# A change to a kernel

A Trainium2 kernel in raw Bass. Each change is traced through the code before it is run; then its result is given, and at the end why.

## The inputs

From the reference program:

~~~python
D_MODEL = 1024
BATCH = 1
SEQ = 512
DEPTH = 1
D_MIX = D_MODEL
D_A = D_MIX // 2
D_B = D_MIX - D_A
CHUNK = 128
H_A = 4
HD_A = D_A // H_A
H_B = 4
HD_B = D_B // H_B
CONV_W = 31
D_FF = 4 * D_MODEL
IN_COLS = 2 * D_A + 2 * D_B
EPS = 1e-6
HEAD_DIM = 64
DSA_HEADS = 8
DIFF_HEADS = 4
DIFF_DIM = 64
IDX_HEADS = 8
IDX_DIM = 64
TOPK_MAX = 256
D_FF_2 = 4 * D_MODEL
ROPE_THETA = 10000.0
Q_BLOCK = 128
NEG = -1e30
DSA_W = DSA_HEADS * HEAD_DIM
DIFF_W = DIFF_HEADS * 2 * DIFF_DIM
MIX_W = DSA_W + DIFF_W
IN_SIZES = (DSA_W, DSA_W, DSA_W,
            IDX_HEADS * IDX_DIM, IDX_DIM, IDX_HEADS,
            DIFF_W, DIFF_W, DIFF_W)
IN_COLS_2 = int(sum(IN_SIZES))
SPLIT_POINTS = tuple(int(v) for v in np.cumsum(IN_SIZES)[:-1])
f32 = jnp.float32
_drawn_inputs = setup_inputs
def setup_inputs(seed=0):
    out = dict(first_inputs(seed))
    for name, value in second_inputs(seed + 1).items():
        if name != "x":
            out[name + "_2"] = value
    return out
def setup_inputs(seed=0):
    import zlib
    import numpy as np
    out = dict(_drawn_inputs(seed))
    spreads = {}
    factors = {'sgu_ln_g': 9.54,
     'sgu_ln_b': 23.607,
     'conv_ln_b': 3.391,
     'g_post_mix_2': 3.989,
     'g_pre_mlp_2': 12.617,
     'g_post_mlp_2': 45.136,
     'g_diff_sub_2': 12.129,
     'lambda_q1_2': 43.528,
     'lambda_k1_2': 200.0,
     'lambda_q2_2': 2.781,
     'sgu_b': 3.059}
    for name, (base, spread) in spreads.items():
        noise = np.random.default_rng([zlib.crc32(name.encode()), seed]).standard_normal(out[name].shape)
        drawn = base * np.exp(spread * noise) if base else spread * noise
        out[name] = __import__('jax').numpy.asarray(drawn.astype(out[name].dtype))
    for name, factor in factors.items():
        out[name] = (out[name] * factor).astype(out[name].dtype)
    return out
~~~

## The kernel

This version passes the check below. Parts that the changes do not touch are left out, as marked.

~~~python
from contextlib import ExitStack
import math
import numpy as np
import concourse.bass as bass
from concourse import mybir
F32 = mybir.dt.float32
F32R = mybir.dt.float32r
ALU = mybir.AluOpType
ACT = mybir.ActivationFunctionType
P = 128
D = 1024
S = 512
KT = D // P
TB = S // P
FF = 4 * D
FT = FF // P
FH = FT // 2
TAPS = 31
# ... lines 19 to 28 left out
ATT_SCALE = 64 ** -0.5
SLOTS = 4
WARM_MIDDLE, WARM_END = 4, 1
POOL_TILES = 2
C_GLU = 0
C_V = C_GLU + 8
C_U = C_V + 4
C_OUT1 = C_U + 4
# ... lines 37 to 48 left out
E_V, E_U, E_OUT1 = 8, 12, 16
# ... lines 50 to 83 left out
ROW_LNG, ROW_LNB, ROW_BS, ROW_LAM = 0, S, 2 * S, 3 * S
NROWS = 3 * S + 4 * HD
def build(nc, a):
    ctx = ExitStack()
    with ctx:
# ... lines 89 to 91 left out
        def at(name, shape, dt, offset):
# ... lines 93 to 97 left out
        def sem(name):
            return ctx.enter_context(nc.semaphore(name))
        x = sb("x", [P, KT, S])
        xh = sb("xh", [P, KT, S], F32R)
        xl = sb("xl", [P, KT, S], F32R)
        raw = [sb(f"raw{i}", [P, 1024]) for i in range(SLOTS)]
# ... lines 104 to 109 left out
        ident = sb("ident", [P, P])
        ones = sb("ones", [P, P])
# ... lines 112 to 114 left out
        eps = sb("eps", [P, 1])
        cols = sb("cols", [P, NCOLS])
        rb = sb("rb", [P, S])
        ss = sb("ss", [P, S])
        sq = [sb(f"sq{i}", [P, S]) for i in range(2)]
# ... lines 120 to 125 left out
        tmb = [sb(f"tmb{i}", [P, S]) for i in range(4)]
# ... lines 127 to 131 left out
        soft = sb("soft", [P, 32])
# ... lines 133 to 136 left out
        ug = at("ug", [P, 4, S], F32, uh_at + half)
        vg = at("vg", [P, TB, 512], F32, uh_at + half + 8192)
        conv_a = at("conv_a", [P, 2, S], F32, ul_at + half)
        conv_o = at("conv_o", [P, 2, S], F32, ul_at + half + 4096)
        cm = at("cm", [P, 2, S], F32, ul_at + half + 8192)
        sguw = at("sguw", [P, 4, P], F32, ul_at + half + 12288)
        rows = at("rows", [P, NROWS], F32, behind)
# ... lines 144 to 152 left out
        probs4 = at("probs4", [P, 4, S], F32, ul_at + 24576)
        rb2 = at("rb2", [P, S], F32, ul_at + 24576)
        ym = at("ym", [P, KT, S], F32, uh_at + 8192)
        y = at("y", [P, KT, S], F32, behind)
        work = at("work", [P, TB, S], F32, behind)
        ki = at("ki", [P, S], F32, behind + 8192)
        cosr = at("cosr", [P, S], F32, behind + 10240)
        sinr = at("sinr", [P, S], F32, behind + 12288)
        probs5 = at("probs5", [P, S], F32, behind + 8192)
        probs6 = at("probs6", [P, S], F32, behind + 14336)
        probs = [probs4[:, i] for i in range(4)] + [probs5[:], probs6[:]]
        pT = [tmp[3], tmb[2]]
        relus = [sq[0], sq[1], tmb[2], tmp[3]]
        kept = [tmb[0], tmb[1], rb, ss]
# ... lines 167 to 172 stand in the diff
        raw_loaded = [sem(f"raw_loaded{i}") for i in range(SLOTS)]
        high_ready, split_ready, chunk_done = sem("high_ready"), sem("split_ready"), sem("chunk_done")
        slot_open = sem("slot_open")
        half_high, half_split = sem("half_high"), sem("half_split")
        consts_ready, table_loaded, sguw_masked = sem("consts_ready"), sem("table_loaded"), sem("sguw_masked")
# ... lines 178 to 183 stand in the diff
        centered, cm_ready, head_sq, silu_ready = (
            sem("centered"), sem("cm_ready"), sem("head_sq"), sem("silu_ready"))
        u_ready, v_stats, v_std, v_factor, v_normed, v_gained, v_done = (
            sem("u_ready"), sem("v_stats"), sem("v_std"), sem("v_factor"), sem("v_normed"),
            sem("v_gained"), sem("v_done"))
        mixed, mix_used = sem("mixed"), sem("mix_used")
        mixa_high, mixa_low, mixb_high, mixb_low = (
            sem("mixa_high"), sem("mixa_low"), sem("mixb_high"), sem("mixb_low"))
        square_ready, uh_ready, ul_ready = sem("square_ready"), sem("uh_ready"), sem("ul_ready")
        natural_done, even_out_done = sem("natural_done"), sem("even_out_done")
        gain_ready, second_mean, lam_dots, x3_ready = (
            sem("gain_ready"), sem("second_mean"), sem("lam_dots"), sem("x3_ready"))
        tables_scaled, rope_step, rope_ready = sem("tables_scaled"), sem("rope_step"), sem("rope_ready")
        rope_moved = [sem("rope_moved_even"), sem("rope_moved_odd")]
        ki_ready, ki_moved, wi_transposed, wnat_ready = (
            sem("ki_ready"), sem("ki_moved"), sem("wi_transposed"), sem("wnat_ready"))
        logit_done, relu_out, score_step, top_step = (
            sem("logit_done"), sem("relu_out"), sem("score_step"), sem("top_step"))
        scores_done, shifted, exp_done, probs_ready, turned, pT_ready, pv_done, o_kept = (
            sem("scores_done"), sem("shifted"), sem("exp_done"), sem("probs_ready"), sem("turned"),
            sem("pT_ready"), sem("pv_done"), sem("o_kept"))
        lam_exp = sem("lam_exp")
        ym_gained, y_scaled, y_gained, x4_step = sem("ym_gained"), sem("y_scaled"), sem("y_gained"), sem("x4_step")
        result_step, pool_result, stored = sem("result_step"), sem("pool_result"), sem("stored")
        def col(name, k, n=1):
            return cols[:, COLS[name] + k:COLS[name] + k + n]
        block = ctx.enter_context(nc.Block())
        @block.sync
# ... lines 212 to 221 stand in the diff
                    sp.dma_start(raw[c][:], stream[bass.ds(i * SLOTS + c, 1), :, :].rearrange("a p n -> (a p) n")
                                 ).then_inc(raw_loaded[c], 16)
            for n in range(CHUNKS // SLOTS * SLOTS, CHUNKS):
                sp.wait_ge(split_ready, n - SLOTS + 1)
                sp.dma_start(raw[n % SLOTS][:], stream[n]).then_inc(raw_loaded[n % SLOTS], 16)
            vector_tiles = KT - POOL_TILES
            for k in range(vector_tiles):
                sp.wait_ge(result_step, 2 * (k - k % 2) + 3 + k % 2)
                sp.dma_start(a["out"][k], x[:, k]).then_inc(stored, 16)
                if k % 3 == 2:
                    j = k // 3
                    sp.wait_ge(pool_result, 2 * j + 2)
                    sp.dma_start(a["out"][vector_tiles + j], x[:, vector_tiles + j]).then_inc(stored, 16)
            sp.wait_ge(stored, 16 * KT)
        @block.gpsimd
        def _(pool):
# ... lines 238 to 291 left out
            def glu(j):
                pool.wait_ge(sig_ready, j + 1)
                pool.wait_ge(glu_ready, j)
                nc.gpsimd.tensor_tensor(gpad[:, j, PAD:], gpad[:, j, PAD:], tmb[j][:], ALU.mult).then_inc(glu_ready, 1)
            def head_low(h):
                pool.wait_ge(mixb_high, h + 1)
                nc.gpsimd.tensor_tensor(ul[:, 4 + h], tmb[2 + h % 2][:], uh[:, 4 + h].bitcast(F32), ALU.subtract
                                        ).then_inc(mixb_low, 1)
            def v_shift():
                for t in range(TB):
                    pool.wait_ge(v_gained, t + 1)
# ... lines 303 to 309 stand in the diff
                if n in after_chunk:
                    after_chunk[n]()
            last_round = (C_OUT2 + 3) // SLOTS
            split_rounds(C_FF1 // SLOTS, last_round)
            for n in range(last_round * SLOTS, last_round * SLOTS + SLOTS):
                split_chunk(n)
                if n == C_OUT2 + 3:
                    for h in range(DIFF_HEADS):
                        pool.wait_ge(xh_ready, 3 * KT + h + 1)
                        nc.gpsimd.tensor_tensor(xl[:, 4 + h], kept[h][:], xh[:, 4 + h].bitcast(F32), ALU.subtract
                                                ).then_inc(xl_ready, 1)
# ... lines 321 to 324 left out
            for k in range(1, KT):
                nc.gpsimd.tensor_tensor(ym[:, k], ym[:, k], rb[:], ALU.mult).then_inc(y_scaled, 1)
# ... lines 327 to 330 left out
            for j in range(POOL_TILES):
                k = KT - POOL_TILES + j
                nc.gpsimd.tensor_tensor(y[:, k], y[:, k], rb[:], ALU.mult).then_inc(pool_result, 1)
                pool.wait_ge(pool_result, 2 * j + 1)
                nc.gpsimd.tensor_tensor(x[:, k], x[:, k], y[:, k], ALU.add).then_inc(pool_result, 1)
        @block.tensor
        def _(pe):
            mm = nc.tensor.matmul
            def three(out, wh_, wl_, mh, ml, start, stop):
# ... lines 340 to 353 stand in the diff
                for j in range(4):
                    s = (n0 + j) % SLOTS
                    pe.wait_ge(split_ready, n0 + j + 1)
                    for t in range(TB):
                        out = bank[(b0 + t) % 4][:]
                        ts = slice(t * P, t * P + P)
                        if j == 0:
                            pe.wait_ge(evacuated, before + t + 1)
                        for kk in range(2):
                            k = 2 * j + kk
                            ws = slice(kk * 512, kk * 512 + 512)
                            mm(out, xh[:, k, ts], wh[s][:, ws], start=k == 0, stop=False)
                            mm(out, xh[:, k, ts], wl[s][:, ws], start=False, stop=False)
                            last = mm(out, xl[:, k, ts], wh[s][:, ws], start=False, stop=k == 7)
                        if j == 3 and t < 3:
                            last.then_inc(natural_done, 1)
                    last.then_inc(chunk_done, 1)
                    for stage in between[j:j + 1]:
                        stage()
            def several(n0, banks, operand, norm_at, norm, evacuated_before=None, lag=0):
                for turn in range(8 + lag * (len(banks) - 1)):
                    if turn == norm_at:
                        norm()
                    for c, b in enumerate(banks):
                        k = turn - lag * c
                        if not 0 <= k < 8:
                            continue
                        s = (n0 + c) % SLOTS
                        ks = slice(k * P, k * P + P)
                        pe.wait_ge(operand[0], operand[1] + k + 1)
                        if n0 + c == 0 and k == 0:
                            pe.wait_ge(half_split, 1)
                        if k == (4 if n0 + c == 0 else 0):
                            pe.wait_ge(split_ready, n0 + c + 1)
                        if k == 0 and evacuated_before is not None:
                            pe.wait_ge(evacuated, evacuated_before + c + 1)
                        last = three(bank[b][:], wh[s][:, ks], wl[s][:, ks], xh[:, k], xl[:, k], k == 0, k == 7)
                        if k == 7:
                            last.then_inc(chunk_done, 1)
            def norm_sums(i, src, which, ready, count, src2=None, at=0):
                if i >= 1 and at == 0:
                    pe.wait_ge(bc_used, i)
                pe.wait_ge(ready, count)
                for t in range(TB):
                    last = mm(NB[:, at + t:at + t + 1], src[:, t * P:t * P + P], inv[:, which:which + 1],
                              start=True, stop=True)
                if src2 is not None:
                    for t in range(TB):
                        last = mm(NB[:, 4 + t:5 + t], src2[:, t * P:t * P + P], inv[:, which:which + 1],
                                  start=True, stop=True)
                last.then_inc(sums_done, 1)
            def norm_sums_last(i, count):
                pe.wait_ge(bc_used, i)
                pe.wait_ge(sq_added, count - 1)
                pe.wait_ge(sq_ready, count)
                for t in range(TB):
                    mm(NB[:, t:t + 1], ss[:, t * P:t * P + P], inv[:, 0:1], start=True, stop=False)
                    last = mm(NB[:, t:t + 1], sq[1][:, t * P:t * P + P], inv[:, 0:1], start=False, stop=True)
                last.then_inc(sums_done, 1)
            def norm_spread(i):
                pe.wait_ge(diag_ready, i + 1)
                mm(NB[:], ones[:], diag[:].rearrange("p a b -> p (a b)"), start=True, stop=True).then_inc(bc_done, 1)
            def conv_center(h):
                if h:
                    pe.wait_ge(cm_ready, h)
                pe.wait_ge(conv_step, (h + 1) * TAPS)
                mm(bank[4][:], center[:], conv_a[:, h % 2], start=True, stop=False)
# ... lines 421 to 461 stand in the diff
                n = C_OUT1 + 4 * side + m
                pe.wait_ge(split_ready, n + 1)
# ... lines 464 to 471 stand in the diff
                        pe.wait_ge((mixa_low, mixb_low)[side], k + 1)
                        ws = slice(k * 256 + o * P, k * 256 + o * P + P)
                        last = three(bank[b][:], wh[n % SLOTS][:, ws], wl[n % SLOTS][:, ws],
                                     uh[:, 4 * side + k], ul[:, 4 * side + k], k == 0, k == 3)
                if ks[-1] == 3:
# ... lines 477 to 494 stand in the diff
            def feed_forward(c0, e0, down0, xl0, ul0, i, squares, together):
                for h in range(2):
                    up0 = c0 + 2 * FH * h
                    first = 0
                    if h == 0:
                        first = 1
                        several(up0, range(together), (xl_ready, xl0), 7, lambda: norm_sums(i, ss, 0, sq_added, squares),
                                evacuated_before=e0 - 4)
                        for c in range(together, 4):
                            pe.wait_ge(split_ready, up0 + c + 1)
                            pe.wait_ge(evacuated, e0 + c - 3)
                            chunk_transposed((up0 + c) % SLOTS, bank[c][:], xh, xl,
                                             halfway=(lambda: norm_spread(i)) if c == together else None)
# ... lines 508 to 513 left out
                    for c in range(4):
# ... lines 515 to 518 left out
                        chunk_transposed((dn0 + c) % SLOTS, bank[4 + o][:], uh, ul, tiles0=8 * kk,
                                         operand=(ul_ready, ul0 + h * FH + 8 * kk) if o == 0 else None,
# ... lines 521 to 534 left out
            def logits(i0):
                for i in range(i0, i0 + 4):
                    tb, h = 1 + i // HEADS, i % HEADS
                    N = (tb + 1) * P
# ... lines 539 to 559 left out
            for t in range(TB):
                last = nc.tensor.transpose(bank[6][:, t * 32:t * 32 + 32], tmp[3][64:96, t * P:t * P + P],
# ... lines 562 to 571 left out
            def scores(n):
                diff, h, tb = tile_of(n)
                N = (tb + 1) * P
# ... lines 575 to 589 left out
            def turn(n):
# ... lines 591 to 597 left out
                for j in range(tb + 1):
                    last = nc.tensor.transpose(out[:, j * P:j * P + P], probs[2 * (n % 3)][:, j * P:j * P + P], ident[:])
                last.then_inc(turned, 1)
            def values(n):
# ... lines 602 to 617 left out
                for j in range(tb + 1):
                    last = mm(out[:, tb * P:tb * P + P], v[:, j, cs], pT[n % 2][:, j * P:j * P + P],
# ... lines 620 to 625 left out
            def out2_piece(piece):
# ... lines 627 to 635 left out
                last = out2_part(o, 4 + k, n % SLOTS, bank[(2, 7)[o % 2]])
# ... lines 637 to 668 left out
            def out2(m, ks):
# ... lines 670 to 675 left out
                for o in (2 * m, 2 * m + 1):
                    if m >= 2:
                        pe.wait_ge(evacuated, E_OUT2 + 8 + o - 3)
                    for k in ks:
                        last = out2_part(o, k, n % SLOTS, bank[OUT2_BANKS[o % 4]])
# ... lines 681 to 689 left out
            norm_spread(12)
            keep_warm(WARM_MIDDLE)
            feed_forward(C_FF2, E_FF2, 16, 4 * KT, 2 * FH, 13, 6 * KT, 3)
            keep_warm(WARM_END)
            norm_sums_last(14, 7 * KT)
            keep_warm(WARM_END)
            norm_spread(14)
        @block.scalar
        def _(act):
# ... lines 699 to 705 stand in the diff
            def norm_rb(i, out, first=None):
                act.wait_ge(bc_done, i + 1)
                if first is not None:
                    act.wait_ge(*first)
                A(out[:], NB[:], ACT.Copy).then_inc(bc_used, 1)
            squares = [0]
            def square(src, scale=1.0):
                i = squares[0]
                if i >= 2:
                    act.wait_ge(sq_added, i - 1)
                A(sq[i % 2][:], src, ACT.Square, scale=scale).then_inc(sq_ready, 1)
                squares[0] += 1
            act.wait_ge(cols_loaded, 16)
            act.wait_ge(consts_ready, 11)
# ... lines 720 to 726 stand in the diff
            norm_rb(0, rb)
            def sigmoid(j):
                act.wait_ge(evacuated, 2 * j + 2)
                A(tmb[j][:], tmp[j][:], ACT.Sigmoid).then_inc(sig_ready, 1)
            def head_in(h):
                act.wait_ge(centered, h + 1)
                if h >= 2:
                    act.wait_ge(bc_used, h)
                    act.wait_ge(sums_done, h)
                A(cm[:, h % 2], bank[4][:], ACT.Copy).then_inc(cm_ready, 1)
                act.wait_ge(cm_ready, h + 1)
                if h < 2:
                    act.wait_ge(sq_added, KT)
                A(sq[h % 2][:], cm[:, h % 2], ACT.Square).then_inc(head_sq, 1)
            def head_out(h):
# ... lines 742 to 746 left out
                A(tmb[2 + h % 2][:], tmp[2 + h % 2][:], ACT.Silu, scale=col("conv_g", h), bias=col("conv_lb", h)
                  ).then_inc(silu_ready, 1)
                act.wait_ge(silu_ready, h + 1)
                A(uh[:, 4 + h], tmb[2 + h % 2][:], ACT.Copy).then_inc(mixb_high, 1)
            def u_gelu(j):
                act.wait_ge(evacuated, E_U + j + 1)
                A(ug[:, j], tmp[j % 2][:], ACT.Gelu).then_inc(u_ready, 1)
            def v_gelu(t):
                if t < 3:
                    act.wait_ge(natural_done, t + 1)
                else:
                    act.wait_ge(chunk_done, C_V + 4)
                A(vg[:, t], bank[t][:], ACT.Gelu, scale=rn1[:, t:t + 1]).then_inc(evacuated, 1)
# ... lines 760 to 786 stand in the diff
            norm_sd(3)
            head_out(2)
            head_in(3)
            norm_sd(4)
            head_out(3)
            for k in range(KT):
                act.wait_ge(evacuated, E_OUT1 + 8 + k + 1)
                A(xh[:, k], x[:, k], ACT.Copy, scale=col("norm2", k)).then_inc(xh_ready, 1)
                if k == 0:
                    act.wait_ge(sums_done, 5)
                square(x[:, k])
            norm_sd(5)
# ... lines 799 to 840 left out
            def relu(i0):
                for i in range(i0, i0 + 4):
                    N = (2 + i // HEADS) * P
# ... lines 844 to 868 left out
            def exp(n):
                diff, h, tb = tile_of(n)
                N = (tb + 1) * P
# ... lines 872 to 876 left out
            def keep_turned(n):
                diff, h, tb = tile_of(n)
                N = (tb + 1) * P
# ... lines 880 to 963 left out
        def _(dve):
            V = nc.vector
# ... lines 966 to 970 left out
            def mul(out, p, q):
                return V.tensor_tensor(out, p, q, ALU.mult)
            squares = [0]
            lows = [0]
            def add_square(acc, first):
                i = squares[0]
                dve.wait_ge(sq_ready, i + 1)
                if first:
                    V.tensor_copy(acc[:], sq[i % 2][:]).then_inc(sq_added, 1)
                else:
                    dve.wait_ge(sq_added, i)
                    V.tensor_tensor(acc[:], acc[:], sq[i % 2][:], ALU.add).then_inc(sq_added, 1)
                squares[0] += 1
            def low_part(k, src, gain):
                dve.wait_ge(xh_ready, lows[0] + 1)
                V.scalar_tensor_tensor(out=xl[:, k], in0=src, scalar=gain, in1=xh[:, k].bitcast(F32),
                                       op0=ALU.mult, op1=ALU.subtract).then_inc(xl_ready, 1)
                lows[0] += 1
# ... lines 989 to 997 left out
            def norm_diag(i, keep=None, last_squares=False):
                dve.wait_ge(sd_ready, i + 1 if i < 8 else i - 1)
                if i:
                    dve.wait_ge(diag_ready, i)
                if last_squares:
                    squares[0] += 1
                    V.reciprocal(rn[:, 0:TB], sd[:, 0:TB]).then_inc(sq_added, 1)
                    dve.wait_ge(sq_added, squares[0])
                else:
                    link(V.reciprocal(rn[:, 0:TB], sd[:, 0:TB]))
                if keep is not None:
                    link(V.tensor_copy(keep[:], rn[:, 0:TB]))
                spread(i, rn[:, 0:TB])
# ... lines 1011 to 1018 stand in the diff
                dve.wait_ge(chunk_done, C_GLU + 2 * j + 1)
                mul(gpad[:, j, PAD:], bank[(2 * j) % 4][:], rb[:]).then_inc(evacuated, 1)
            def gate(j):
                dve.wait_ge(chunk_done, C_GLU + 2 * j + 2)
                mul(tmp[j][:], bank[(2 * j + 1) % 4][:], rb[:]).then_inc(evacuated, 1)
            def glu(j):
                dve.wait_ge(sig_ready, j + 1)
                mul(gpad[:, j, PAD:], gpad[:, j, PAD:], tmb[j][:]).then_inc(glu_ready, 1)
            steps = [0]
            def conv(taps):
                for i in range(steps[0], steps[0] + taps):
# ... lines 1030 to 1047 stand in the diff
                dve.wait_ge(chunk_done, C_U + j + 1)
                dve.wait_ge(evacuated, E_U)
                if j >= 2:
                    dve.wait_ge(u_ready, j - 1)
                else:
                    dve.wait_ge(sig_ready, 4)
                mul(tmp[j % 2][:], bank[j % 4][:], rb[:]).then_inc(evacuated, 1)
            def head_scale(h):
                dve.wait_ge(bc_done, h + 2)
                if h >= 2:
                    dve.wait_ge(silu_ready, h - 1)
                mul(tmp[2 + h % 2][:], cm[:, h % 2], NB[:]).then_inc(bc_used, 1)
            def head_low(h):
                dve.wait_ge(mixb_high, h + 1)
                dve.wait_ge(mixb_low, h)
                V.tensor_tensor(ul[:, 4 + h], tmb[2 + h % 2][:], uh[:, 4 + h].bitcast(F32), ALU.subtract
                                ).then_inc(mixb_low, 1)
            def v_moments(t):
                dve.wait_ge(evacuated, E_V + t + 1)
                link(V.bn_stats(stats[:, t, 0:6], vg[:, t]))
                V.bn_aggr(mvs[:, t, 0:2], stats[:, t, 0:6]).then_inc(v_stats, 1)
            def v_factors():
                dve.wait_ge(v_std, 1)
                link(V.reciprocal(mvs[:, :, 3:4], mvs[:, :, 2:3]))
                link(mul(mvs[:, :, 5:6], mvs[:, :, 0:1], mvs[:, :, 3:4]))
                V.tensor_scalar(mvs[:, :, 4:5], mvs[:, :, 5:6], -1.0, None, ALU.mult).then_inc(v_factor, 1)
            def v_gain(t):
                dve.wait_ge(v_normed, t + 1)
                mul(vg[:, t], vg[:, t], rows[:, ROW_LNG:ROW_LNG + S]).then_inc(v_gained, 1)
            def gated(h):
                dve.wait_ge(mixed, h + 1)
                dve.wait_ge(u_ready, h + 1)
                if h >= 2:
                    dve.wait_ge(mixa_low, h - 1)
                mul(tmb[h % 2][:], bank[5 + h % 2][:], ug[:, h]).then_inc(mix_used, 1)
            def gated_low(h):
                dve.wait_ge(mixa_high, h + 1)
                V.tensor_tensor(ul[:, h], tmb[h % 2][:], uh[:, h].bitcast(F32), ALU.subtract).then_inc(mixa_low, 1)
            def out1(k, side):
                dve.wait_ge(chunk_done, C_OUT1 + 4 * side + k // 2 + 1)
                if side:
                    dve.wait_ge(evacuated, E_OUT1 + KT)
                b = (0, 1, 2, 3, 5, 6, 2, 3)[k] if side else k % 4
# ... lines 1091 to 1161 stand in the diff
            def x1_low(k):
                low_part(k, x[:, k], col("norm2", k))
            for k in range(4):
                out1(k, 1)
            x1_low(0)
            x1_low(1)
            add_square(ss, True)
            out1(4, 1)
            out1(5, 1)
            add_square(ss, False)
            for k in range(2, 6):
                x1_low(k)
                add_square(ss, False)
# ... lines 1175 to 1276 left out
            def index_scores(i0):
                for i in range(i0, i0 + 4):
                    tb, h = 1 + i // HEADS, i % HEADS
                    N = (tb + 1) * P
                    dve.wait_ge(relu_out, i + 1)
                    w = wnat[:, tb, h:h + 1]
                    if h == 0:
                        dve.wait_ge(wnat_ready, 1)
                        ins = V.tensor_scalar(work[:, tb, 0:N], relus[i % 4][:, 0:N], w, None, ALU.mult)
                    else:
                        dve.wait_ge(score_step, i)
                        ins = V.scalar_tensor_tensor(out=work[:, tb, 0:N], in0=relus[i % 4][:, 0:N], scalar=w,
# ... lines 1289 to 1294 left out
            def top(rounds):
                for _ in range(rounds):
                    for q in range(3):
                        N = (q + 2) * P
# ... lines 1299 to 1301 left out
                    for q in range(3):
                        N = (q + 2) * P
# ... lines 1304 to 1329 left out
            def shift(n):
                diff, h, tb = tile_of(n)
                N = (tb + 1) * P
# ... lines 1333 to 1335 left out
                for e in range(2 if diff else 1):
# ... lines 1337 to 1339 left out
                    V.tensor_tensor_reduce(out=probs[slot][:, 0:N], in0=bank[4 + i % 2][:, 0:N], in1=m,
                                           scale=-ATT_SCALE, scalar=3e38, op0=ALU.add, op1=ALU.min,
                                           accum_out=soft[:, slot:slot + 1]).then_inc(shifted, 1)
            def normalise(n):
                diff, h, tb = tile_of(n)
                N = (tb + 1) * P
# ... lines 1346 to 1388 left out
            for c, steps in enumerate(STEPS_AFTER):
# ... lines 1390 to 1402 left out
                if c == 6:
                    dve.wait_ge(top_step, marks[0])
                    for tb in range(1, TB):
                        N = (tb + 1) * P
# ... lines 1407 to 1454 left out
def kernel(**inputs):
# ... lines 1456 to 1474 left out
    u, v, val, gate = (w_in[:, 512 * i:512 * i + 512] for i in range(4))
    glu = np.stack([tiles(val, P), tiles(gate, P)], axis=1).reshape(8, P, 1024)
    w2 = f["w_in_2"][0]
    at = np.cumsum([0, 512, 512, 512, 512, 64, 8, 512, 512, 512])
# ... lines 1479 to 1489 left out
    rows = [f["sgu_ln_g"], f["sgu_ln_b"], f["sgu_b"], f["lambda_q1_2"], f["lambda_k1_2"], f["lambda_q2_2"],
# ... lines 1491 to 1511 left out
~~~

## The check

Each version is built for the chip and then run in the instruction-level simulator with its race detector on. The run must end, and the outputs must be finite and agree with the reference within bounds. A version can fail by a data race, a semaphore race, a deadlock, NaN or inf, wrong values, a read of memory that it has not written, or a refusal by the build. The simulator fills memory that was never written with NaN and refuses most reads of bytes that still belong to an earlier tile.

## Change 1, to the kernel above

~~~diff
--- before.py
+++ after.py
@@ -167,6 +167,9 @@
         assert behind + 16384 <= nc.sbuf_usable_end, (behind + 16384, nc.sbuf_usable_end)
         bank = [ctx.enter_context(nc.psum_tensor(f"bank{i}", [P, S], F32)) for i in range(8)]
         NB = bank[7]
+        xg_bank = [bank[4], bank[5]]
+        sq_bank = [bank[6], bank[3]]
+        conv_acc = [bank[5], bank[6]]
         x_loaded = [sem(f"x_loaded{k}") for k in range(KT)]
         cols_loaded, rows_loaded, sguw_loaded, tables_loaded = (
             sem("cols_loaded"), sem("rows_loaded"), sem("sguw_loaded"), sem("tables_loaded"))
@@ -178,6 +181,7 @@
         sums_done, sd_ready, diag_ready, bc_done, bc_used = (
             sem("sums_done"), sem("sd_ready"), sem("diag_ready"), sem("bc_done"), sem("bc_used"))
         xh_ready, xl_ready, sq_ready, sq_added = sem("xh_ready"), sem("xl_ready"), sem("sq_ready"), sem("sq_added")
+        xg_ready = sem("xg_ready")
         evacuated, down_out = sem("evacuated"), sem("down_out")
         dve_chain = sem("dve_chain")
         sig_ready, glu_ready, conv_step = sem("sig_ready"), sem("glu_ready"), sem("conv_step")
@@ -212,10 +216,11 @@
         def _(sp):
             stream = a["wstream"]
             for k in range(KT):
-                for c in {0: (0,), 2: (1,), 7: (2,)}.get(k, ()):
+                for c in {0: (0,), 2: (1,)}.get(k, ()):
                     sp.dma_start(raw[c][:], stream[c]).then_inc(raw_loaded[c], 16)
                 sp.dma_start(x[:, k], a["xT"][k]).then_inc(x_loaded[k], 16)
-            sp.dma_start(raw[3][:], stream[3]).then_inc(raw_loaded[3], 16)
+            for c in (2, 3):
+                sp.dma_start(raw[c][:], stream[c]).then_inc(raw_loaded[c], 16)
             with sp.Fori(1, CHUNKS // SLOTS) as i:
                 for c in range(SLOTS):
                     sp.wait_ge(split_ready, i * SLOTS + (c - SLOTS + 1))
@@ -303,7 +308,7 @@
                     nc.gpsimd.tensor_tensor(vg[:, t], vg[:, t], rows[:, ROW_LNB:ROW_LNB + S], ALU.add
                                             ).then_inc(v_done, 1)
             after_chunk = {C_GLU + 7: lambda: glu(1), C_V + 1: lambda: glu(2), C_U: lambda: glu(3),
-                           C_U + 2: lambda: head_low(0), C_OUT1 + 1: v_shift, C_OUT1 + 3: lambda: head_low(1),
+                           C_U + 2: lambda: head_low(0), C_OUT1: v_shift, C_OUT1 + 3: lambda: head_low(1),
                            C_OUT1 + 7: lambda: head_low(2)}
             for n in range(SLOTS, C_FF1):
                 split_chunk(n)
@@ -340,14 +345,14 @@
                 mm(out, wh_, mh, start=start, stop=False)
                 mm(out, wh_, ml, start=False, stop=False)
                 return mm(out, wl_, mh, start=False, stop=stop)
-            def chunk_transposed(s, out, mh, ml, operand=None, tiles0=0, start=True, stop=True, halfway=None):
+            def chunk_transposed(s, out, mh, ml, operand=None, tiles0=0, start=True, stop=True, halfway=None, at=3):
                 for k in range(8):
                     if operand is not None:
                         pe.wait_ge(operand[0], operand[1] + k + 1)
                     ks = slice(k * P, k * P + P)
                     last = three(out, wh[s][:, ks], wl[s][:, ks], mh[:, tiles0 + k], ml[:, tiles0 + k],
                                  start and k == 0, stop and k == 7)
-                    if k == 3 and halfway is not None:
+                    if k == at and halfway is not None:
                         halfway()
                 last.then_inc(chunk_done, 1)
             def group_natural(n0, b0, before, between=()):
@@ -421,41 +426,42 @@
                 mm(bank[4][:], center[:], conv_o[:, h % 2], start=False, stop=True).then_inc(centered, 1)
             def mix_tokens(h):
                 if h == 0:
+                    pe.wait_ge(rows_loaded, 16)
                     pe.wait_ge(sguw_masked, 1)
                     pe.wait_ge(v_done, TB)
-                if h >= 2:
-                    pe.wait_ge(mix_used, h - 1)
-                out = bank[5 + h % 2]
+                pe.wait_ge(evacuated, E_U + h + 1)
+                out = bank[h]
+                bias = rows[:, ROW_BS + h * P:ROW_BS + h * P + P].unsqueeze(1).to_broadcast([P, TB, P])
+                mm(out[:].rearrange("p (a b) -> p a b", a=TB), ident[:], bias, start=True, stop=False)
                 for c in range(TB):
-                    mm(out[:, c * P:c * P + P], vg[:, c, h * P:h * P + P], sguw[:, h], start=True, stop=False)
-                    last = mm(out[:, c * P:c * P + P], ones[0:1, :], rows[0:1, ROW_BS + h * P:ROW_BS + h * P + P],
-                              start=False, stop=True)
+                    last = mm(out[:, c * P:c * P + P], vg[:, c, h * P:h * P + P], sguw[:, h],
+                              start=False, stop=c == TB - 1)
                 last.then_inc(mixed, 1)
             def keep_warm(turns):
                 for _ in range(turns):
                     mm(bank[0][:], ones[:], mask[:], start=True, stop=True)
             pe.wait_ge(consts_ready, 11)
-            several(C_GLU, (0, 1), (xl_ready, 0), 8, lambda: norm_sums(0, ss, 0, sq_added, KT), lag=2)
-            norm_spread(0)
-            for n in range(C_GLU + 2, C_V):
+            several(C_GLU, (0, 1), (xl_ready, 0), -1, None, lag=2)
+            pe.wait_ge(split_ready, 3)
+            chunk_transposed(2, bank[2][:], xh, xl, halfway=lambda: norm_sums(0, ss, 0, sq_added, KT), at=4)
+            pe.wait_ge(split_ready, 4)
+            chunk_transposed(3, bank[3][:], xh, xl, halfway=lambda: norm_spread(0), at=1)
+            for n in range(C_GLU + 4, C_V):
                 pe.wait_ge(split_ready, n + 1)
-                if n >= 4:
-                    pe.wait_ge(evacuated, n - 3)
+                pe.wait_ge(evacuated, n - 3)
                 chunk_transposed(n % SLOTS, bank[n % 4][:], xh, xl)
-                if n == C_GLU + 7:
-                    conv_center(0)
-            group_natural(C_V, 0, E_V - 4, between=(lambda: norm_sums(1, sq[0], 1, head_sq, 1), lambda: norm_spread(1),
-                                                    lambda: None, lambda: conv_center(1)))
+            group_natural(C_V, 0, E_V - 4, between=(lambda: conv_center(0), lambda: norm_sums(1, sq[0], 1, head_sq, 1),
+                                                    lambda: norm_spread(1)))
             for m in range(4):
                 n = C_U + m
                 pe.wait_ge(split_ready, n + 1)
                 pe.wait_ge(evacuated, n - 3)
                 chunk_transposed(n % SLOTS, bank[m][:], xh, xl)
-                if m == 0:
+                if m == 1:
+                    conv_center(1)
+                if m == 2:
                     norm_sums(2, sq[1], 1, head_sq, 2)
-                if m == 1:
-                    norm_spread(2)
-            pe.wait_ge(rows_loaded, 16)
+            norm_spread(2)
             for h in range(4):
                 mix_tokens(h)
             def out1(side, m, ks):
@@ -464,8 +470,10 @@
                 for o in range(2):
                     out = 2 * m + o
                     b = (0, 1, 2, 3, 5, 6, 2, 3)[out] if side else out % 4
-                    if ks[0] == 0 and side and m == 2:
-                        pe.wait_ge(mix_used, 4)
+                    if ks[0] == 0 and not side and out < 4:
+                        pe.wait_ge(mix_used, out + 1)
+                    elif ks[0] == 0 and side and m == 2:
+                        pe.wait_ge(conv_step, 4 * TAPS)
                     elif ks[0] == 0:
                         pe.wait_ge(evacuated, E_OUT1 + (out + 5 if side else out - 3))
                     for k in ks:
@@ -477,18 +485,18 @@
                     last.then_inc(chunk_done, 1)
             for m in range(4):
                 out1(0, m, range(4))
-                if m == 0:
+                if m == 2:
                     conv_center(2)
-                if m == 1:
-                    norm_sums(3, sq[0], 1, head_sq, 3)
-                if m == 2:
-                    norm_spread(3)
+            norm_sums(3, sq[0], 1, head_sq, 3)
+            out1(1, 0, range(2))
+            norm_spread(3)
+            out1(1, 1, range(2))
+            out1(1, 0, range(2, 3))
+            out1(1, 1, range(2, 3))
             conv_center(3)
-            out1(1, 0, range(3))
+            out1(1, 2, range(3))
             norm_sums(4, sq[1], 1, head_sq, 4)
-            out1(1, 1, range(3))
             norm_spread(4)
-            out1(1, 2, range(3))
             for m in range(3):
                 out1(1, m, range(3, 4))
             out1(1, 3, range(4))
@@ -699,7 +707,7 @@
             A = nc.scalar.activation
             act.dma_start(cols[:], a["cols"]).then_inc(cols_loaded, 16)
             act.wait_ge(consts_ready, 11)
-            A(soft[:, 0:1], eps[:], ACT.Copy).then_inc(table_loaded, 1)
+            A(soft[:, 0:1], eps[:], ACT.Sqrt).then_inc(table_loaded, 1)
             def norm_sd(i):
                 act.wait_ge(sums_done, i + 1 if i < 7 else i)
                 A(sd[:, 0:TB], NB[:, 0:TB], ACT.Sqrt, bias=eps[:]).then_inc(sd_ready, 1)
@@ -720,7 +728,14 @@
             for k in range(KT):
                 act.wait_ge(x_loaded[k], 16)
                 A(xh[:, k], x[:, k], ACT.Copy, scale=col("norm1", k)).then_inc(xh_ready, 1)
-                square(x[:, k])
+                if k >= 2:
+                    act.wait_ge(xl_ready, k - 1)
+                A(xg_bank[k % 2][:], x[:, k], ACT.Copy, scale=col("norm1", k)).then_inc(xg_ready, 1)
+            for k in range(KT):
+                if k >= 2:
+                    act.wait_ge(sq_added, k - 1)
+                A(sq_bank[k % 2][:], x[:, k], ACT.Square).then_inc(sq_ready, 1)
+            squares[0] += KT
             act.dma_start(sguw[:], a["sguw"]).then_inc(sguw_loaded, 16)
             act.dma_start(rows[:], a["rows"].partition_broadcast(P)).then_inc(rows_loaded, 16)
             norm_sd(0)
@@ -760,27 +775,25 @@
             def a_high(h):
                 act.wait_ge(mix_used, h + 1)
                 A(uh[:, h], tmb[h % 2][:], ACT.Copy).then_inc(mixa_high, 1)
-            sigmoid(0)
-            sigmoid(1)
-            sigmoid(2)
+            for j in range(4):
+                sigmoid(j)
             head_in(0)
-            sigmoid(3)
             norm_sd(1)
             head_out(0)
             for t in range(TB):
                 v_gelu(t)
             act.wait_ge(v_stats, TB)
             A(mvs[:, :, 2:3], mvs[:, :, 1:2], ACT.Sqrt, bias=eps[:]).then_inc(v_std, 1)
-            head_in(1)
-            norm_sd(2)
             act.wait_ge(v_factor, 1)
             for t in range(TB):
                 A(vg[:, t], vg[:, t], ACT.Identity, scale=mvs[:, t, 3:4], bias=mvs[:, t, 4:5]).then_inc(v_normed, 1)
             u_gelu(0)
             u_gelu(1)
+            head_in(1)
+            u_gelu(2)
+            norm_sd(2)
+            u_gelu(3)
             head_out(1)
-            u_gelu(2)
-            u_gelu(3)
             for h in range(4):
                 a_high(h)
             head_in(2)
@@ -1011,8 +1024,18 @@
             dve.wait_ge(cols_loaded, 16)
             dve.wait_ge(consts_ready, 11)
             for k in range(KT):
-                low_part(k, x[:, k], col("norm1", k))
-                add_square(ss, k == 0)
+                dve.wait_ge(xh_ready, k + 1)
+                dve.wait_ge(xg_ready, k + 1)
+                V.tensor_tensor(xl[:, k], xg_bank[k % 2][:], xh[:, k].bitcast(F32), ALU.subtract).then_inc(xl_ready, 1)
+            lows[0] += KT
+            for k in range(KT):
+                dve.wait_ge(sq_ready, k + 1)
+                if k == 0:
+                    V.tensor_copy(ss[:], sq_bank[0][:]).then_inc(sq_added, 1)
+                else:
+                    dve.wait_ge(sq_added, k)
+                    V.tensor_tensor(ss[:], sq_bank[k % 2][:], ss[:], ALU.add).then_inc(sq_added, 1)
+            squares[0] += KT
             norm_diag(0, keep=rn1)
             dve.wait_ge(bc_used, 1)
             def value(j):
@@ -1030,18 +1053,20 @@
                     j, t = divmod(i, TAPS)
                     if t == 0:
                         dve.wait_ge(glu_ready, j + 1)
-                        if j >= 2:
-                            dve.wait_ge(centered, j - 1)
-                    acc = (conv_o if t % 2 else conv_a)[:, j % 2]
+                    if t == TAPS - 2 and j >= 2:
+                        dve.wait_ge(centered, j - 1)
+                    acc = conv_acc[i % 2][:]
                     src = gpad[:, j, t:t + S]
                     w = col("conv_w", j * TAPS + t)
+                    if i >= 2:
+                        dve.wait_ge(conv_step, i - 1)
                     if t == 0:
                         ins = V.tensor_scalar(acc, src, w, col("conv_b", j), ALU.mult, ALU.add)
                     elif t == 1:
                         ins = V.tensor_scalar(acc, src, w, None, ALU.mult)
                     else:
-                        dve.wait_ge(conv_step, i - 1)
-                        ins = V.scalar_tensor_tensor(out=acc, in0=src, scalar=w, in1=acc, op0=ALU.mult, op1=ALU.add)
+                        out = (conv_o if t % 2 else conv_a)[:, j % 2] if t >= TAPS - 2 else acc
+                        ins = V.scalar_tensor_tensor(out=out, in0=src, scalar=w, in1=acc, op0=ALU.mult, op1=ALU.add)
                     ins.then_inc(conv_step, 1)
                 steps[0] += taps
             def u_scale(j):
@@ -1091,71 +1116,70 @@
                 V.tensor_tensor(x[:, k], bank[b][:], x[:, k], ALU.add).then_inc(evacuated, 1)
             value(0)
             gate(0)
+            value(1)
             glu(0)
-            conv(5)
-            value(1)
-            conv(8)
+            conv(3)
             gate(1)
-            conv(2)
             conv(6)
             value(2)
+            conv(7)
+            gate(2)
+            conv(7)
+            value(3)
+            conv(7)
+            gate(3)
+            conv(1)
+            conv(18)
+            norm_diag(1)
+            conv(2)
+            head_scale(0)
             conv(8)
-            gate(2)
-            conv(2)
-            conv(6)
-            value(3)
-            conv(8)
-            gate(3)
-            conv(2)
-            conv(3)
-            norm_diag(1)
-            conv(4)
-            head_scale(0)
-            conv(2)
-            conv(14)
             dve.wait_ge(rows_loaded, 16)
             for t in range(TB):
                 v_moments(t)
-            conv(2)
+            conv(3)
             v_factors()
+            u_scale(0)
             conv(3)
-            norm_diag(2)
             for t in range(TB):
                 v_gain(t)
-            u_scale(0)
+            u_scale(1)
+            conv(3)
+            u_scale(2)
+            conv(2)
+            norm_diag(2)
             conv(4)
-            u_scale(1)
+            u_scale(3)
             head_scale(1)
-            conv(8)
-            u_scale(2)
-            conv(7)
-            u_scale(3)
-            conv(2)
+            conv(1)
             gated(0)
             gated(1)
             gated_low(0)
             gated(2)
             gated_low(1)
             gated(3)
-            conv(1)
             gated_low(2)
+            conv(2)
             gated_low(3)
-            rest = 4 * TAPS - steps[0]
-            conv(rest - 16)
             out1(0, 0)
+            conv(4)
             out1(1, 0)
-            conv(5)
-            norm_diag(3)
             conv(4)
             out1(2, 0)
+            conv(4)
             out1(3, 0)
+            conv(4)
+            out1(4, 0)
+            conv(5)
+            out1(5, 0)
+            conv(3)
+            norm_diag(3)
+            out1(6, 0)
+            conv(3)
             head_scale(2)
-            conv(5)
-            out1(4, 0)
-            out1(5, 0)
-            conv(2)
-            out1(6, 0)
             out1(7, 0)
+            conv(20)
+            assert steps[0] == 4 * TAPS
             norm_diag(4)
             head_scale(3)
             head_low(3)
~~~

### Trace

1. Hunks in order.
- Names: `xg_bank` = banks 4, 5; `sq_bank` = banks 6, 3; `conv_acc` = banks 5, 6; new semaphore `xg_ready`.
- SP: chunks 2 and 3 load after all of x.
- Pool: `v_shift` moves from after chunk C_OUT1+1 to after C_OUT1.
- PE: `chunk_transposed` gains `at`; `mix_tokens` writes `bank[h]`, with a bias matmul through `ident`; the norm, `conv_center` and `out1` orders change; side 0 waits `mix_used`, and side 1 m=2 waits `conv_step`.
- ACT: Sqrt warms the table; scaled x goes to banks 4/5 and squares to banks 6/3; sigmoid, head and gelu order changes.
- DVE: lows and square sums read those banks; conv accumulates in banks 5/6 and writes SBUF only at taps 29 and 30; the schedule is reordered.

2. Start-up, banks 4/5. ACT writes `xg_bank[k % 2]`. For k=2 it waits `xl_ready` 1, so low 0 has finished reading bank 4; for k=7 it waits 6, so low 5 has left bank 5. DVE waits `xg_ready` k+1. The subtract takes one PSUM and one SBUF input, and a VectorE instruction may take at most one tensor input from PSUM, as the Trainium skill's PSUM page states. Legal and ordered.

3. Start-up, banks 6/3. Square k=2 waits `sq_added` 1, and k=7 waits 6. Could PE's chunk 3 write `bank[3]` while square 7 is being read there? Chunk 2 calls `norm_sums(0, ss, 0, sq_added, KT)` after k=4, which waits `sq_added` 8 ahead of chunk 3 on the PE queue. This closes it. `several` with `norm_at` -1 never calls `None`, since turns start at 0. `norm_spread(0)` inside chunk 3 needs `diag_ready` 1, which depends only on `sums_done` 1.

4. Loads and pool. Slots 2 and 3 keep their own `raw_loaded` semaphores, one load each, so the later position starves nobody. `v_shift` after chunk 16 waits `v_gained` 4; the PE chunks up to C_U+3 = 15 are split by then, so the gains are reachable.

5. GLU. n=4 waits `evacuated` 1 (value 0, bank 0), n=7 waits 4 (gate 1, bank 3): right. Conv steps before `conv(18)`: 3+6+7+7+7+1 = 31. The next tap needs `glu_ready` 2, from pool after chunk 7, whose split needs nothing later. `conv_center(0)` waits 31 and is met.

6. Conv accumulator. Step i uses bank 5 if i is even, 6 if odd, and waits `conv_step` i-1, so step i-2 is complete. Trip i=2 waits 1: step 0 done. At the turn, i=31 writes bank 6, last read by i=29, with a wait of 30; i=32 writes bank 5, last read by i=30, with a wait of 31. Last, i=123 waits 122. SBUF reuse for j=2 is guarded by `dve.wait_ge(centered, j - 1)` at tap 29, before either output. in0 is SBUF and in1 PSUM: legal. The chain itself holds.

7. V/U phase for deadlock. `conv_center(1)` waits 62: 31+18+2+8+3 = 62 before `v_factors()`. `norm_sums(2)` needs `head_sq` 2 from `head_in(1)`, behind `u_gelu(1)`, which needs `evacuated` 14 from `u_scale(1)` and so chunk 13, finished before `conv_center(1)`. `norm_diag(2)` follows `u_scale(2)`, whose chunk 14 precedes `norm_sums(2)`. `norm_spread(2)` then feeds `head_scale(1)`. No cycle. The waits in lines 742 to 746 of `head_out` are left out.

8. `mix_tokens`. Each h waits `evacuated` E_U+h+1, so `u_scale(h)` has emptied `bank[h]`. The bias matmul with `start=True` covers all 512 columns and the four others accumulate. `rows_loaded` is waited. The product plus bias therefore lands in banks 0, 1, 2, 3, and `mixed` counts it. Who reads those banks under that numbering?

9. The consumer is `gated(h)`. Its line is printed in the kernel and lies between the hunks at 1030 and 1091, whose offsets (+25 after the first, +25 at the second) leave no room for an edit: `mul(tmb[h % 2][:], bank[5 + h % 2][:], ug[:, h]).then_inc(mix_used, 1)`. It still reads banks 5 and 6, while the mix result now sits in banks 0 to 3. Banks 5 and 6 hold `conv_acc`. So `gated(0)` multiplies `ug` by a conv partial sum, and the mix result is discarded: finite but wrong.

10. Is that read also unordered? Steps before `gated(0)`: 62 + 3 (after `u_scale(0)`) + 3 (after `u_scale(1)`) + 2 + 4 + 1 = 75. The last is i=74, even, tap 12 of j=2, writing bank 5. `gated(0)` follows directly and reads bank 5. Its waits are `mixed` 1 and `u_ready` 1. `mixed` comes from PE, whose latest `conv_step` wait is 62; `u_ready` 1 comes from ACT, which knows nothing of step 74. No wait for `conv_step` 75 stands between the pair.
The Trainium skill's VectorE page says the DRAIN after every op does not make a same-engine read-after-write safe and that a semaphore removes the stale read. Issue order on DVE is thus no proof of completion.

11. `gated(1)` reads bank 6, last written by i=73. Step 74 waited only `conv_step` 73, meaning index 72 finished. Index 73 is not awaited either, so this pair is unordered as well. The code elsewhere waits on DVE's own completions for such pairs, as in `dve.wait_ge(conv_step, i - 1)` and the `link` calls. `gated(2)` and `gated(3)` repeat the wrong banks.

12. Later places. Side 0 outputs 0 to 3 wait `mix_used` out+1; since `gated` does not read banks 0 to 3 there is no conflict there, only loss of the data. Side 1 m=2 writes banks 5 and 6 after `conv_step` 124, when conv is done. `conv_center(2)` needs 93: 77 after `gated_low(2)` and `conv(2)`, then four times 4 gives 93 after `out1(3, 0)`, whose chunk precedes it. Then 5+3+3+20 reaches 124 = 4*31, so the assertion holds, and `conv_center(3)` follows. No hang appears.

13. Weighing. One cause, the unchanged `bank[5 + h % 2]` in `gated`, has two consequences. Values in the token mixing branch would be wrong on every schedule. The read is also an unsynchronised read-after-write on PSUM banks 5 and 6 against conv steps 74 and 73, present on every schedule and met by the race detector during the run, before the outputs are compared. The forecast is a data race, with wrong values as the alternative if the detector passes over same-engine pairs.

Verdict before the run: it fails with a data race (chance of passing: 3 in 100).

### Result

The version failed with a data race.

~~~text
RaceCondition: Single-core race (core 0)
READ(bank5) without proper synchronization with prior op WRITE(bank5) which is DVE instruction #128, but this READ is only synchronized with DVE instructions through #124.
Prior Instruction I-6227 : DVE TensorScalarPtr wait:S[conv_step]>=73 out=[dt.float32@bank5_set:[[512, 128], [1, 512]]] in=[dt.float32@gpad_104_set+1096:[[2168, 128], [1, 512]], dt.float32@cols_72_set+143:[[193, 128], [1, 1]], dt.float32@bank5_set:[[512, 128], [1, 512]]] op0=AluOpType.mult reverse0=False op1=AluOpType.add reverse1=False apply_transpose=False is_tensor_scalar_addr=False is_scalar_tensor_tensor=True is_tensor_tensor_scan=False negate_second_output=False  update:S[conv_step]++1
Current Instruction I-6230 : DVE TensorTensor wait:S[u_ready]>=1 out=[dt.float32@tmb0_86_set:[[512, 128], [1, 512]]] in=[dt.float32@bank5_set:[[512, 128], [1, 512]], dt.float32@ug_97_set:[[2048, 128], [1, 512]]] op=AluOpType.mult  update:S[mix_used]++1
~~~

## Trying a fix

Steps 9 to 11 found it. I-6230 is `gated(0)`, a DVE read of `bank5` waiting `u_ready` 1; I-6227 is conv step 74, writing that bank after `conv_step` 73. A repair must make `gated` read `bank[h]`, where `mix_tokens` now writes; an added wait would only order a wrong operand.

~~~diff
--- before.py
+++ after.py
@@ -1105,5 +1105,5 @@
                 if h >= 2:
                     dve.wait_ge(mixa_low, h - 1)
-                mul(tmb[h % 2][:], bank[5 + h % 2][:], ug[:, h]).then_inc(mix_used, 1)
+                mul(tmb[h % 2][:], bank[h][:], ug[:, h]).then_inc(mix_used, 1)
             def gated_low(h):
                 dve.wait_ge(mixa_high, h + 1)
~~~

`mixed` h+1 orders PE's write of `bank[h]` before the read, and side 0 of `out1` waits `mix_used` out+1 before it overwrites that bank. Banks 5 and 6 stay with the conv chain until `conv_step` 124. No count changes. The remaining risk is a fault hidden behind the first: the reordered heads rest on left-out waits, and the bias group with one final stop has not yet been compared. A pass is the likelier end. Chance of passing: 88 in 100.

The patched version passed the check.

The run confirms that the patched version passes the check, though it was not run on a chip. The patch cures the fault: each `gated(h)` takes the mix result from `bank[h]`, with no wait added and nothing of the change given up. The order of the heads rests in part on lines left out (742 to 746 in `head_out`); the pass supports it, but the printed code does not show it. No other line had to be changed for the check to pass, and no hunk was tested alone.

## Why change 1 failed

The deciding rule: a VectorE read of what an earlier VectorE instruction wrote needs a wait or an explicit drain, because, as the Trainium skill's VectorE page states, the DRAIN that follows every op does not make it safe.

Before the change `mix_tokens` wrote the very banks that `gated` read, `mixed` ordered that read, and conv accumulated in SBUF.

A chip would be harmed: by the code, every `gated` call multiplies `ug` by conv sums instead of the mix, whatever the timing (not run).

The trace in hindsight. The forecast was right. Steps 9 and 10 decided it, and both hold. Recounted: 62 conv steps at `conv_center(1)`, 75 before `gated(0)`, 93 at `conv_center(2)`, 124 in total.

The result settles that the detector counts this same-engine pair on VectorE, the doubt left in step 13. The message names only the `gated(0)` pair; the bank 6 race of step 11 and the wrong values of step 9 were not shown by a run. The patched version has neither, since `gated` no longer reads banks 5 and 6. Step 7 noted the left-out waits of `head_out`; the patched version's pass supports its finding of no hang.

To carry over. When a change moves a producer to other PSUM banks and gives the old banks to another accumulator, look up every consumer by its bank expression, including lines that the diff does not show, and check what its semaphores order against the new writer.
